# A change to a kernel

A Trainium2 kernel in Tile. Each change is traced through the code before it is run; then its result is given, and at the end why.

## The inputs

From the reference program:

~~~python
D_MODEL = 1024
BATCH = 1
SEQ = 2048
DEPTH = 1
CTX_LEN = 256
GRID_W = 64
EPS = 1e-6
NEG_INF = -1e30
GDN_HEADS = 4
GDN_DK = 128
GDN_DV = 128
GDN_QKV = GDN_HEADS * (2 * GDN_DK + GDN_DV)
GDN_WIDTH = GDN_HEADS * GDN_DV
SHORT_CONV = 5
CHUNK = 64
ATT_HEADS = 8
ATT_KV_HEADS = 2
ATT_GROUP = ATT_HEADS // ATT_KV_HEADS
ATT_HD = 64
ATT_WIDTH = ATT_HEADS * ATT_HD
ATT_KV_WIDTH = ATT_KV_HEADS * ATT_HD
WINDOW = 128
ATT_BLOCK = 128
ROPE_BASE = 10000.0
AXIS_DIM = ATT_HD // 2
STATE_SIZES = (GDN_QKV, 2 * GDN_HEADS, 2 * GDN_HEADS, ATT_KV_WIDTH, ATT_KV_WIDTH)
REST_SIZES = (GDN_WIDTH, ATT_WIDTH, ATT_WIDTH, D_MODEL, D_MODEL)
N_STATE = GDN_QKV + 4 * GDN_HEADS + 2 * ATT_KV_WIDTH
N_IN = N_STATE + GDN_WIDTH + 2 * ATT_WIDTH + 2 * D_MODEL
kernel_name = 'hybrid_gdn_swa_prefix_dit'
_drawn_inputs = setup_inputs
def setup_inputs(seed: int = 0) -> dict:
    key = jax.random.key(seed)
    ks = jax.random.split(key, 18)
    f32 = jnp.float32
    def nrm(k, shape, s):
        return jax.random.normal(k, shape, f32) * s
    x = nrm(ks[0], (BATCH, SEQ, D_MODEL), 1.0)
    c = nrm(ks[1], (BATCH, D_MODEL), 1.0)
    ctx = nrm(ks[2], (BATCH, CTX_LEN, D_MODEL), 1.0)
    c_ctx = nrm(ks[3], (D_MODEL,), 1.0)
    norm_w = 1.0 + nrm(ks[4], (DEPTH, D_MODEL), 0.02)
    w_mod = nrm(ks[5], (DEPTH, D_MODEL, 3 * D_MODEL), 0.5 * D_MODEL ** -0.5)
    b_mod = nrm(ks[6], (DEPTH, 3 * D_MODEL), 0.01)
    w_in = nrm(ks[7], (DEPTH, D_MODEL, N_IN), D_MODEL ** -0.5)
    conv_w = nrm(ks[8], (DEPTH, SHORT_CONV, GDN_QKV), SHORT_CONV ** -0.5)
    a_log = jnp.log(jax.random.uniform(ks[9], (DEPTH, 2, GDN_HEADS), f32, 1.0, 16.0))
    dt = jnp.exp(jax.random.uniform(ks[10], (DEPTH, 2, GDN_HEADS), f32, math.log(1e-3), math.log(1e-1)))
    dt_bias = dt + jnp.log(-jnp.expm1(-dt))
    gdn_norm_w = 1.0 + nrm(ks[11], (DEPTH, GDN_DV), 0.02)
    q_norm_w = 1.0 + nrm(ks[12], (DEPTH, ATT_HD), 0.02)
    k_norm_w = 1.0 + nrm(ks[13], (DEPTH, ATT_HD), 0.02)
    sink = nrm(ks[14], (DEPTH, ATT_HEADS), 0.5)
    w_proj_a = nrm(ks[15], (DEPTH, GDN_WIDTH, D_MODEL), GDN_WIDTH ** -0.5)
    w_proj_b = nrm(ks[16], (DEPTH, ATT_WIDTH, D_MODEL), ATT_WIDTH ** -0.5)
    w_out = nrm(ks[17], (DEPTH, D_MODEL, D_MODEL), D_MODEL ** -0.5)
    return {'x': x, 'c': c, 'ctx': ctx, 'c_ctx': c_ctx, 'norm_w': norm_w, 'w_mod': w_mod,
            'b_mod': b_mod, 'w_in': w_in, 'conv_w': conv_w, 'a_log': a_log, 'dt_bias': dt_bias,
            'gdn_norm_w': gdn_norm_w, 'q_norm_w': q_norm_w, 'k_norm_w': k_norm_w, 'sink': sink,
            'w_proj_a': w_proj_a, 'w_proj_b': w_proj_b, 'w_out': w_out}
def setup_inputs(seed=0):
    import zlib
    import numpy as np
    out = dict(_drawn_inputs(seed))
    spreads = {}
    factors = {'ctx': 7.737,
     'c_ctx': 3.769,
     'norm_w': 8.0,
     'b_mod': 8.0,
     'a_log': 3.843,
     'gdn_norm_w': 8.0,
     'q_norm_w': 8.0,
     'k_norm_w': 8.0,
     'sink': 8.0}
    for name, (base, spread) in spreads.items():
        noise = np.random.default_rng([zlib.crc32(name.encode()), seed]).standard_normal(out[name].shape)
        drawn = base * np.exp(spread * noise) if base else spread * noise
        out[name] = jnp.asarray(drawn.astype(out[name].dtype))
    for name, factor in factors.items():
        out[name] = (out[name] * factor).astype(out[name].dtype)
    return out
~~~

## The kernel

This version passes the check below. Parts that the changes do not touch are left out, as marked.

~~~python
from contextlib import ExitStack, nullcontext
import numpy as np
import concourse.bass as bass
import concourse.tile as tile
from concourse import mybir
F32 = mybir.dt.float32
F32R = mybir.dt.float32r
BF16 = mybir.dt.bfloat16
AF = mybir.ActivationFunctionType
ALU = mybir.AluOpType
AX = mybir.AxisListType
PSUM = bass.MemoryType.PSUM
DRAM = bass.MemoryType.DRAM
L, LC, D = 2048, 256, 1024
KT = D // 128
NB, NCB = L // 128, LC // 128
NC = NB + NCB
# ... lines 18 to 22 left out
def f32(ap):
    return ap.bitcast(F32)
def hybrid(tc, ins, out, dbg=None, upto=9):
    nc = tc.nc
    V, S, G, T = nc.vector, nc.scalar, nc.gpsimd, nc.tensor
# ... lines 28 to 30 left out
def _hybrid(ctx, tc, nc, V, S, G, T, ins, out, dbg, upto):
    dma = nc.sync.dma_start
# ... lines 33 to 38 left out
    def mem(tag):
        if dbg is not None:
            print("MEM", tag, tile.free_sbuf_bytes_per_partition(tc))
    def dump(name, t):
        if dbg is not None and name in dbg:
# ... lines 44 to 64 left out
    glo = pers.tile([128, NC, 8], F32R, name="glo")
    many = lambda nm, n, shape: [dscr(f"{nm}{i}", shape) for i in range(n)]
    Ksp = dscr("Ksp", [2, 2, 128, NC * 128])
    Vsp = dscr("Vsp", [NC, 128, 2, 128])
    Rsp = dscr("Rsp", [NC, 128, 256])
    Qsp = dscr("Qsp", [NB, 128, 8, 128])
    kTsp = dscr("kTsp", [H, 128, NC * 128])
    qTsp = dscr("qTsp", [H, 128, L])
    ksp = dscr("ksp", [NC, 128, H, 128])
    vsp = dscr("vsp", [NC, 128, H, 128])
    Dsp = dscr("Dsp", [NC, 128, H, 128])
    Nsp = [dscr(f"Nsp{d}", [NC, H, 2, 64, 64]) for d in range(2)]
    offsp = [dscr(f"offsp{d}", [NC, 64, H, 64]) for d in range(2)]
    QDsp = dscr("QDsp", [NB, 128, H, 128])
    brT = dscr("brT", [NC, 8, 128])
    Xset = [many(f"Xsp{d}_", 2, [8, H, 2, 64, 64]) for d in range(2)]
# ... lines 81 to 92 left out
    def hpool(name, groups):
        p = tc.tile_pool(name=name, bufs=1, side="right", reuse_waits="tile")
        hpools.append(p)
        p_ = p.__enter__()
# ... lines 97 to 104 left out
    pst = {"left": None, "right": None, "n": 0}
    def psum_phase(side, **banks):
        if pst[side]:
            pst[side][0].__exit__(None, None, None)
            pst[side] = None
        if banks:
            pst["n"] += 1
            pool = tc.tile_pool(name=f"ps{pst['n']}", bufs=1, space=PSUM, side=side, reuse_waits="tile")
            pst[side] = (pool, pool.__enter__(), banks)
            for tag, n in banks.items():
                pst[side][1].tile([128, 1024 if tag == "sc" else 512], F32, name=f"{tag}_", tag=tag, bufs=n)
    def psum(tag, shape, dt=F32, name=None):
        _, p, banks = pst["left" if tag in pst["left"][2] else "right"]
        return p.tile(shape, dt, name=name or tag, tag=tag, bufs=banks[tag])
    def acc(shape, dt=F32, name="acc"):
        return psum("acc", shape, dt, name)
    psum_phase("left", acc=3)
    psum_phase("right", hps=4, kt=1)
    def hsrc(c):
        if c < NCB:
            return hh[4][:, :, c * 128:c * 128 + 128], hl[4][:, :, c * 128:c * 128 + 128]
        b = c - NCB
        o = (b % 4) * 128
        return hh[b // 4][:, :, o:o + 128], hl[b // 4][:, :, o:o + 128]
    def scalars1():
        S.activation(al, al, AF.Exp)
        V.tensor_scalar(al, al, -1.0, None, op0=ALU.mult)
        sh = [128, NC, 8]
        S.activation(beta, bg[:, :, 0:8], AF.Exp, scale=-1.0)
        V.tensor_scalar(beta, beta, 1.0, None, op0=ALU.add)
# ... lines 135 to 137 left out
        V.tensor_tensor(xx, bg[:, :, 8:16], dtb.unsqueeze(1).to_broadcast(sh), op=ALU.add)
        S.activation(e, xx, AF.Abs)
        S.activation(e, e, AF.Exp, scale=-1.0)
        V.tensor_scalar(d, e, 2.0, None, op0=ALU.add)
        V.reciprocal(d, d)
        V.tensor_tensor(e, e, d, op=ALU.mult)
        V.tensor_tensor(d, e, e, op=ALU.mult)
        p = py.tile([128, 512], F32, name="spp", tag="cacc")[:, 0:144].rearrange("p (c n) -> p c n", n=8)
        V.memset(p, 1.0 / 17)
        for n in range(15, 0, -2):
            V.tensor_tensor(p, p, d, op=ALU.mult)
            V.tensor_scalar(p, p, 1.0 / n, None, op0=ALU.add)
        V.tensor_tensor(p, p, e, op=ALU.mult)
        V.tensor_scalar(xx, xx, 0.0, None, op0=ALU.max)
        V.scalar_tensor_tensor(p, p, 2.0, xx, op0=ALU.mult, op1=ALU.add)
        V.tensor_tensor(g, p, al.unsqueeze(1).to_broadcast(sh), op=ALU.mult)
        V.tensor_copy(ghi, g)
        V.tensor_tensor(glo, g, f32(ghi), op=ALU.subtract)
    def decays(pool, matr, c, le, ge):
        dps = psum("gps", [128, H, 128], name="dps")
        n = 0
        for d, m in ((0, le), (1, ge)):
            for gx in (ghi, glo):
# ... lines 161 to 164 left out
                else:
                    (G, V, V)[n].tensor_tensor(gm, f32(gx)[:, c, d * 4:d * 4 + 4].unsqueeze(2).to_broadcast([128, H, 128]),
                                               m.unsqueeze(1).to_broadcast([128, H, 128]), op=ALU.mult)
# ... lines 168 to 172 left out
    def mod_gate(pool, ones):
        for n in range(2):
            cs_ = slice(2 * D + n * 512, 2 * D + n * 512 + 512)
            gacc = pool.tile([128, 512], F32, name="gacc", bufs=1)
            for k in range(KT):
                wm = pool.tile([128, 512], F32, name="wmg", bufs=2)
                dma(wm, ins["w_mod"][0, k * 128:(k + 1) * 128, cs_])
                S.activation(wm if k else gacc, wm, AF.Copy, scale=silc[:, k, 0:1])
                if k:
                    G.tensor_tensor(gacc, gacc, wm, op=ALU.add)
                yield
            yield
# ... lines 185 to 187 left out
            dma(grow, ins["b_mod"][:, cs_])
            V.tensor_tensor(grow, gsum, grow, op=ALU.add)
            V.tensor_scalar(grow, grow, 0.5, None, op0=ALU.mult)
            dma(gsp[:, n * 512:n * 512 + 512], grow)
            yield
    def weights(src, kt, by_act=False):
        wh = wq.tile([128, KT, 128], F32R, name="wh")
        wl = wq.tile([128, KT, 128], F32R, name="wl")
        for k in range(0, kt, 4):
            wr = wq.tile([128, 4, 128], F32, name="wr", bufs=2)
            dma(wr, src[k * 128:(k + 4) * 128].rearrange("(k p) c -> p k c", p=128))
            if by_act:
                S.copy(wh[:, k:k + 4], wr)
            else:
                G.tensor_scalar(wh[:, k:k + 4], wr, 1.0, 1.0, op0=ALU.mult, op1=ALU.mult)
            V.tensor_tensor(wl[:, k:k + 4], wr, f32(wh[:, k:k + 4]), op=ALU.subtract)
        return wh, wl
    ORDER = [8, 9, 10, 11, 4, 5, 6, 7]
    if True:
        px_ = tc.tile_pool(name="p0x", bufs=6, reuse_waits="tile")
        px = px_.__enter__()
        pm_ = tc.tile_pool(name="p0m", bufs=1, side="right", reuse_waits="tile")
        pm = pm_.__enter__()
        rows = pm.tile([40, 128], F32, name="rows")
        for r, n, src in ((0, 8, ins["c"]), (8, 8, ins["c_ctx"].rearrange("(o n) -> o n", o=1)),
                          (16, 8, ins["norm_w"]), (24, 16, ins["b_mod"][:, 0:2 * D])):
# ... lines 214 to 221 left out
        S.activation(ct, cc_, AF.Tanh, scale=0.5)
        V.scalar_tensor_tensor(ct, ct, 1.0, cc_, op0=ALU.add, op1=ALU.mult)
        V.tensor_scalar(silc, ct, 0.5, None, op0=ALU.mult)
        sil4 = pm.tile([128, KT, 4], F32R, name="sil4")
        V.tensor_copy(sil4[:, :, 0:2], silc)
        V.tensor_tensor(sil4[:, :, 2:4], silc, f32(sil4[:, :, 0:2]), op=ALU.subtract)
        sel = pm.tile([4, 2], F32, name="sel")
        V.tensor_tensor(sel, ident[0:4, 0:2], ident[0:4, 2:4], op=ALU.add)
        def load_x(c):
            xt = px.tile([128, D], F32, name="xt")
            src = ins["ctx"][0, c * 128:(c + 1) * 128] if c < NCB else ins["x"][0, (c - NCB) * 128:(c - NCB + 1) * 128]
            dma(xt, src)
            return xt
        def norm_x(c, xt):
            ss = px.tile([128, 2], F32, name="ss")
            for j in range(2):
                junk = px.tile([128, 512], BF16, name="junk", bufs=1)
                xs = xt[:, j * 512:(j + 1) * 512]
                if j == 0:
                    S.activation(junk, xs, AF.Square, scale=D ** -0.5, accum_out=ss[:, j:j + 1])
                else:
                    junk2 = px.tile([128, 512], BF16, name="junk2", bufs=1)
                    V.scalar_tensor_tensor(junk2, xs, 1.0 / D, xs, op0=ALU.mult, op1=ALU.mult, accum_out=ss[:, j:j + 1])
            V.tensor_scalar(ss[:, 0:1], ss[:, 0:1], ss[:, 1:2], EPS, op0=ALU.add, op1=ALU.add)
            rsq(rstd[:, c:c + 1], ss[:, 0:1])
# ... lines 247 to 249 left out
        for j in range(2):
            mps = [psum("acc" if n == 0 else "hps", [4, 512], name=f"mps{n}") for n in range(2)]
            for k in range(KT):
                wm = pm.tile([128, D], F32, name="wm", bufs=7)
                wm_dma = dma(wm, ins["w_mod"][0, k * 128:(k + 1) * 128, j * D:j * D + D])
                wmh = pm.tile([128, D], F32R, name="wmh", bufs=2)
                wml = pm.tile([128, D], F32R, name="wml", bufs=2)
                S.copy(wmh, wm)
                V.tensor_tensor(wml, wm, f32(wmh), op=ALU.subtract)
# ... lines 259 to 262 left out
                if j == 0 and 2 <= k < 2 + NCB:
                    c = k - 2
                    pre.append(load_x(c))
                    norm_x(c, pre[c])
            mrow = pm.tile([4, D], F32, name="mrow", tag="wm", bufs=7)
            for n in range(2):
                (V.tensor_copy if n % 2 else S.copy)(mrow[:, n * 512:n * 512 + 512], mps[n])
# ... lines 270 to 273 left out
            V.tensor_tensor(mt, mtp, bm[:, j * 8:j * 8 + 8].unsqueeze(2).to_broadcast([128, 8, 2]), op=ALU.add)
            if j == 0:
                V.tensor_copy(modB, mt)
            else:
                V.scalar_tensor_tensor(modA, mt, 1.0, nw.unsqueeze(2).to_broadcast([128, KT, 2]), op0=ALU.add, op1=ALU.mult)
        def make_h(xts, hi, lo, cc):
            n = len(xts) * 128
            for k in range(0, KT, 2):
                h32 = px.tile([128, 2, 256], F32, name="h32", bufs=2)
                for i in range(2):
                    ps = psum("hps", [128, 512])
                    for j, xt in enumerate(xts):
# ... lines 286 to 288 left out
                G.tensor_scalar(hi[:, k:k + 2], h32[:, :, :n], 1.0, 1.0, op0=ALU.mult, op1=ALU.mult)
                V.tensor_tensor(lo[:, k:k + 2], h32[:, :, :n], f32(hi[:, k:k + 2]), op=ALU.subtract)
        pm_.__exit__(None, None, None)
        hpool("hB2", [3])
        hpool("hC", [4])
        pa_ = tc.tile_pool(name="p1a", bufs=2, side="right", reuse_waits="tile")
        pa = pa_.__enter__()
        pw_ = tc.tile_pool(name="p1w", bufs=1, side="right", reuse_waits="tile")
        pw = pw_.__enter__()
        make_h(pre, hh[4], hl[4], 1)
        def tm_weights(col, n):
            wh = pw.tile([128, KT, NST], F32R, name="wh", tag="wh")
            wl = pw.tile([128, KT, NST], F32R, name="wl", tag="wl")
            for k in range(KT):
                wr = pw.tile([128, NST], F32, name="wr", tag="wr", bufs=3)
                dma(wr[:, :n], w_in[k * 128:(k + 1) * 128, col:col + n])
                S.copy(wh[:, k, :n], wr[:, :n])
                V.tensor_tensor(wl[:, k, :n], wr[:, :n], f32(wh[:, k, :n]), op=ALU.subtract)
# ... lines 307 to 315 left out
        with tc.issue_after(wm_dma.ins):
            wh, wl = tm_weights(C_ST, NST)
        with tc.issue_after(wm_dma.ins):
            dma(al, ins["a_log"].rearrange("o d h -> o (d h)").to_broadcast([128, 8]))
            dma(dtb, ins["dt_bias"].rearrange("o d h -> o (d h)").to_broadcast([128, 8]))
        def norm_w(pool, nm):
            wn = pool.tile([128, 2, 64], F32, name="wn", bufs=1)
            with tc.issue_after(wm_dma.ins):
                dma(wn[:, 0], ins[nm].to_broadcast([128, 64]))
            x, y = (wn[:, j].rearrange("p (a h f) -> p a h f", a=2, h=2) for j in range(2))
            G.tensor_copy(y[:, :, 0], x[:, :, 1])
            G.tensor_copy(y[:, :, 1], x[:, :, 0])
            return wn
        def qk_norm_rope(pool, bufs, ps, nh, c, wn):
            ps = ps.rearrange("p (h d) -> p h d", d=64)
            sq = pool.tile([128, 4, 64], F32, name="sq", tag="sq", bufs=bufs)
            S.activation(sq[:, :nh], ps, AF.Square)
            ss = pool.tile([128, 4], F32, name="ssn", bufs=bufs)
            V.tensor_reduce(ss[:, :nh], sq[:, :nh], axis=AX.X, op=ALU.add)
            V.tensor_scalar(ss[:, :nh], ss[:, :nh], 1.0 / 64, EPS, op0=ALU.mult, op1=ALU.add)
            rsq(ss[:, :nh], ss[:, :nh])
            xn = pool.tile([128, 4, 64], F32, name="xn", bufs=bufs)[:, :nh]
            V.tensor_tensor(xn, ps, ss[:, :nh].unsqueeze(2).to_broadcast([128, nh, 64]), op=ALU.mult)
            y = xn
            if c < NCB:
                V.tensor_tensor(y, xn, wn[:, 0].unsqueeze(1).to_broadcast([128, nh, 64]), op=ALU.mult)
                return y
            cw = pool.tile([128, 2, 64], F32, name="cw", bufs=bufs)
            with tc.issue_after(wm_dma.ins):
                dma(cw, ins["k_rope"][(c - NCB) * 128:(c - NCB + 1) * 128])
            G.tensor_tensor(cw, cw, wn, op=ALU.mult)
            t2 = pool.tile([128, 4, 64], F32, name="t2", tag="sq", bufs=bufs)[:, :nh]
            halves = lambda t: t.rearrange("p h (a b f) -> p h a b f", a=2, b=2)
            sw = cw[:, 1].rearrange("p (a b f) -> p a b f", a=2, b=2)
            for b in range(2):
                V.tensor_tensor(halves(t2)[:, :, :, b], halves(xn)[:, :, :, 1 - b],
                                sw[:, :, b].unsqueeze(1).to_broadcast([128, nh, 2, 16]), op=ALU.mult)
            G.tensor_tensor(y, xn, cw[:, 0].unsqueeze(1).to_broadcast([128, nh, 64]), op=ALU.mult)
            V.tensor_tensor(y, y, t2, op=ALU.add)
            return y
        def state_pair(c, pss):
            raw = pa.tile([128, 2, 256], F32, name="raw")
            for i, ps in enumerate(pss):
# ... lines 359 to 403 stand in the diff
                        T.transpose(kt[:, h, x], kh[:, h, x].rearrange("p r d -> p (r d)"), identr)
                ks = pb.tile([128, 2, 2, 128], F32, name="ks", tag="o")
                S.copy(ks, f32(kt))
                dma(Ksp[:, :, :, (c + i) * 128:(c + i + 1) * 128].rearrange("h x p t -> p h x t"), ks)
            yield
        def q_block(pool, c, hv, ps, wn):
            y = qk_norm_rope(pool, 2, ps, 4, c, wn)
            qh = pb.tile([128, 4, 2, 64], F32R, name="qh", tag="st")
            S.copy(qh[:, :, 0], y)
            V.tensor_tensor(qh[:, :, 1], y, f32(qh[:, :, 0]), op=ALU.subtract)
            kt = psum("zt", [128, 4, 128], F32R)
            for h in range(4):
                T.transpose(kt[:, h], qh[:, h].rearrange("p x d -> p (x d)"), identr)
            qs = pb.tile([128, 4, 128], F32, name="qs", tag="o")
            S.copy(qs, f32(kt))
            adma(Qsp[c - NCB, :, hv * 4:hv * 4 + 4], qs)
        mem("p1a")
        state_pair(0, [tm_dense(c, wh, wl, NST) for c in range(NCB)])
        for gi in range(8):
            xts = []
            for j in range(2):
                c = NCB + gi * 2 + j
                with tc.issue_after(wm_dma.ins):
                    xts.append(load_x(c))
                norm_x(c, xts[j])
            o = gi % 2 * 256
            make_h(xts, hh[gi // 2][:, :, o:o + 256], hl[gi // 2][:, :, o:o + 256], 0)
            if gi == 7:
                px_.__exit__(None, None, None)
                wq_ = tc.tile_pool(name="wts", bufs=2, reuse_waits="tile")
                wq = wq_.__enter__()
            c = NCB + gi * 2
            state_pair(c, [tm_dense(c + j, wh, wl, NST) for j in range(2)])
        first_w = weights(w_in[:, ORDER[0] * 128:ORDER[0] * 128 + 128], KT)
        pw_.__exit__(None, None, None)
        pa_.__exit__(None, None, None)
    mem("after p1a")
    pers2_ = tc.tile_pool(name="pers2", bufs=1)
    pers2 = pers2_.__enter__()
    mats = pers2.tile([128, 5, 128], F32, name="mats")
    dma(mats, ins["k_mats"][1:6].rearrange("m p c -> p m c"))
    le, ge, gt, lt, ones = (mats[:, j] for j in range(5))
    br = pers2.tile([128, NC, 8], F32, name="br")
    brs = pers2.tile([128, NC, 8], F32, name="brs")
    npre = pers2.tile([128, NC, 8], F32, name="npre")
    suf = pers2.tile([128, NC, 8], F32, name="suf")
    tot = pers2.tile([128, NC, 8], F32, name="tot")
    ssk = pers2.tile([128, NC, H], F32, name="ssk")
    rk2 = pers2.tile([128, NC, H], F32, name="rk2")
    rin = pers2.tile([128, NC, H], F32, name="rin")
    alpha = pers2.tile([128, NB, H], F32, name="alpha")
    cw = pers2.tile([128, 12, 5], F32, name="cw")
# ... lines 456 to 461 left out
    def scalars2(pool):
        for d in range(2):
            V.tensor_tensor(br[:, :, d * 4:d * 4 + 4], beta[:, :, d * 4:d * 4 + 4], rk2, op=ALU.mult)
        for d in range(2):
            gd = g[:, :, d * 4:d * 4 + 4]
            for m, dst in (((le, ge)[d], npre), ((gt, lt)[d], suf), (ones, tot)):
                ps = psum("gps", [128, NC, 4])
# ... lines 469 to 471 left out
        V.tensor_tensor(brs, br, suf, op=ALU.mult)
# ... lines 473 to 478 left out
    psum_phase("right", zt=3, gps=2)
    ev_ = tc.tile_pool(name="ev", bufs=2, reuse_waits="tile")
    ev = ev_.__enter__()
    py_ = tc.tile_pool(name="p1y", bufs=2, reuse_waits="tile")
    py = py_.__enter__()
    pb_ = tc.tile_pool(name="p1b", bufs=2, reuse_waits="tile")
    pb = pb_.__enter__()
    for t in range(5):
        dma(cw[:, :, t], ins["conv_w"][0, t].rearrange("(m p) -> p m", p=128))
    last_conv = [None]
    def conv(y, m, n):
        a = py.tile([128, 512], F32, name="cacc")[:, :n]
        S.activation(a, y[:, 0:n], AF.Copy, scale=cw[:, m, 0:1])
        for t in range(1, 5):
            V.scalar_tensor_tensor(a, y[:, t:t + n], cw[:, m, t:t + 1], a, op0=ALU.mult, op1=ALU.add)
        S.activation(y[:, 0:n], a, AF.Tanh, scale=0.5)
        last_conv[0] = V.scalar_tensor_tensor(a, y[:, 0:n], 1.0, a, op0=ALU.add, op1=ALU.mult)
        return a
    def decay_of(h, c0, nn):
        dt = pb.tile([128, 4, 128], F32, name="dtl", bufs=1)[:, :nn]
# ... lines 499 to 505 left out
    def finish(m, z, c0, n):
        h = m % 4
        nn = n // 128
        b0 = c0 - NCB
# ... lines 510 to 520 left out
        if m < 8:
            dt = decay_of(h, c0, nn)
            for j in range(nn):
                junk = pb.tile([128, 128], BF16, name="junk", bufs=1)
                dst = ssk[:, c0 + j, h:h + 1] if m >= 4 else alpha[:, b0 + j, h:h + 1]
                S.activation(junk, ps[:, j], AF.Square, accum_out=dst)
# ... lines 527 to 535 left out
        if m >= 4:
            st = pb.tile([128, 4, 128], F32, name="st")[:, :nn]
            S.copy(st, ps[:, :nn])
            spill((ksp if m < 8 else vsp)[c0:c0 + nn, :, h], st)
        if 4 <= m < 8:
# ... lines 541 to 544 left out
            S.copy(pt, pps[:, :nn])
            spill_blocks(0, pt, c0, nn, h)
    def qkv(order, after, w=None, beside=()):
        w = w or weights(w_in[:, order[0] * 128:order[0] * 128 + 128], KT)
        beside = iter(beside)
        for mi, m in enumerate(order):
            segs = [(hh[4], hl[4], 0, LC)] if m >= 4 else []
            segs += [(hh[gi], hl[gi], NCB + gi * 4, 512) for gi in range(4)]
            ys = []
            for si, (xh, xl, c0, n) in enumerate(segs):
                ps = acc([128, 512], name="lps")[:, :n]
                fm_dense(ps, w, xh, xl)
                y = py.tile([128, 516], F32, name="y", bufs=4)
                S.copy(y[:, 2:2 + n], ps)
                if c0 <= NCB:
                    V.memset(y[:, 0:2], 0.0)
                else:
                    V.tensor_copy(y[:, 0:2], ys[-1][0][:, 512:514])
                    V.tensor_copy(ys[-1][0][:, 514:516], y[:, 2:4])
                if c0 == 0 or c0 == NCB + 12:
                    V.memset(y[:, n + 2:n + 4], 0.0)
                ys.append((y, c0, n))
                if si == 1:
                    nxt = order[mi + 1] if mi + 1 < len(order) else after
                    wnext = None if nxt is None else weights(w_in[:, nxt * 128:nxt * 128 + 128], KT)
                if si == len(segs) - 1:
                    w = wnext
                    done = [ys[-2], ys[-1]]
                elif c0 > NCB or c0 == 0:
                    done = [ys[-1 if c0 == 0 else -2]]
                else:
                    done = []
                for y_, c_, n_ in done:
                    finish(m, conv(y_, m, n_), c_, n_)
                next(beside, None)
            if 4 <= m < 8:
                sk = ssk[:, :, m % 4]
                G.tensor_scalar(sk, sk, 4 * EPS, 1.0, op0=ALU.add, op1=ALU.mult)
                V.reciprocal(rk2[:, :, m % 4], sk)
                rsq(rin[:, :, m % 4], sk, 1)
            if m < 4:
                aq = alpha[:, :, m]
                G.tensor_scalar(aq, aq, 4 * EPS, 1.0, op0=ALU.add, op1=ALU.mult)
# ... lines 588 to 617 stand in the diff
            col = C_QB + hv * 256
            for k in range(0, KT, 2):
                wr = wq.tile([128, 2, 256], F32, name="wrq", tag="wr")
                dma(wr, w_in[k * 128:(k + 2) * 128, col:col + 256].rearrange("(k p) c -> p k c", p=128))
                G.tensor_scalar(wh[:, k:k + 2], wr, 1.0, 1.0, op0=ALU.mult, op1=ALU.mult)
                V.tensor_tensor(wl[:, k:k + 2], wr, f32(wh[:, k:k + 2]), op=ALU.subtract)
# ... lines 624 to 630 stand in the diff
        for _ in jobs:
            pass
    bs_ = tc.tile_pool(name="base", bufs=1, side="right", reuse_waits="tile")
    bs = bs_.__enter__()
    def runs(chunks):
        out = []
        for i, c in enumerate(chunks):
            if out and c == out[-1][1] + out[-1][2]:
                out[-1][2] += 1
            else:
                out.append([i, c, 1])
        return out
    def base(si, npool, pool, fr, bk):
        n = 8 * len(fr)
        h1 = max(32, n)
        N = npool.tile([128, 64, 64], F32, name="N")
        nb = npool.tile([128, 64], F32, name="nb")
        if n < h1:
            G.memset(N[0:h1], 0.0)
            G.memset(nb[0:h1], 0.0)
        for d, chunks in ((0, fr), (1, bk)):
            for i0, c, k in runs(chunks):
                p0 = d * h1 + i0 * 8
                dma(nb[p0:p0 + 8 * k], brT[c:c + k, d * 4:d * 4 + 4].rearrange("c h (b t) -> c (h b) t", b=2))
                dma(N[p0:p0 + 8 * k], Nsp[d][c:c + k].rearrange("c h b r i -> (c h b) r i"))
        for q in range(4):
            r, w = slice(q * 16, q * 16 + 16), q * 16 + 16
            V.tensor_tensor(N[0:h1, r, 0:w], N[0:h1, r, 0:w],
                            nb[0:h1, 0:w].unsqueeze(1).to_broadcast([h1, 16, w]), op=ALU.mult)
            V.tensor_tensor(N[h1:h1 + n, r, 0:w], N[h1:h1 + n, r, 0:w],
                            nb[h1:h1 + n, r].unsqueeze(2).to_broadcast([n, 16, w]), op=ALU.mult)
        yield 9
        A = N[0:h1 + n]
        for m in range(1, 63):
# ... lines 665 to 667 left out
            V.tensor_tensor(tv, A[:, m + 1:, m].unsqueeze(2).to_broadcast([h1 + n, r, m]),
                            A[:, m, 0:m].unsqueeze(1).to_broadcast([h1 + n, r, m]), op=ALU.mult)
            V.tensor_tensor(A[:, m + 1:, 0:m], A[:, m + 1:, 0:m], tv, op=ALU.add)
            yield 2 * (65 + 1.04 * r * m) / 1e3
        for q in range(4):
            r, w = slice(q * 16, q * 16 + 16), 64 - q * 16
            G.affine_select(A[:, r, q * 16:], A[:, r, q * 16:], pattern=[[1, 16], [-1, w]], base=0,
                            channel_multiplier=0, compare_op=ALU.is_gt, fill=0.0)
        V.memset(A.rearrange("p r c -> p (r c)")[:, ::65], 1.0)
        for d, chunks in ((0, fr), (1, bk)):
            p0 = d * h1
            dma(Xset[d][si].rearrange("c h b r j -> (c h b) (r j)"), N[p0:p0 + n].rearrange("p r j -> p (r j)"))
            for ci, c in enumerate(chunks):
                Xsp[d][c] = Xset[d][si][ci]
        yield 1
    def base4(fr, bk):
# ... lines 684 to 688 left out
        G.memset(nb[0:32], 1.0)
        G.memset(nc_, 1.0)
# ... lines 691 to 694 left out
        G.memset(X, 0.0)
        for q in range(4):
            G.memset(X[q * 32:q * 32 + 32].rearrange("p r s -> p (r s)")[:, 16 * q:16 * q + 976:65], 1.0)
        yield
        for q in range(4):
            r, w = slice(q * 16, q * 16 + 16), q * 16 + 16
            V.tensor_tensor(N[0:32, r, 0:w], N[0:32, r, 0:w], nc_[:, 0:w].unsqueeze(1).to_broadcast([32, 16, w]), op=ALU.mult)
            V.tensor_tensor(N[0:32, r, 0:w], N[0:32, r, 0:w], nb[0:32, r].unsqueeze(2).to_broadcast([32, 16, w]), op=ALU.mult)
        for q in range(1, 4):
            dma(N[q * 32:q * 32 + 32], N[0:32])
        yield
        for m in range(63):
            r, n = 63 - m, m // 4 + 1
            tv = tmp[:, :r * n].rearrange("p (r s) -> p r s", s=n)
            V.tensor_tensor(tv, N[:, m + 1:, m].unsqueeze(2).to_broadcast([128, r, n]),
                            X[:, m, 0:n].unsqueeze(1).to_broadcast([128, r, n]), op=ALU.mult)
            V.tensor_tensor(X[:, m + 1:, 0:n], X[:, m + 1:, 0:n], tv, op=ALU.add)
            if m % 6 == 5:
                yield
        for d, chunks in ((0, fr), (1, bk)):
            for ci, c in enumerate(chunks):
# ... lines 716 to 718 left out
        yield
# ... lines 720 to 724 left out
    def rest_run(ev, job, m, gi):
# ... lines 726 to 729 left out
        S.activation(t, ps, AF.Tanh, scale=0.5)
        if m < 8:
            V.scalar_tensor_tensor(t, t, 1.0, ps, op0=ALU.add, op1=ALU.mult)
# ... lines 733 to 736 left out
    LAT = lambda *cs: [NCB + c for c in cs]
    mem("p1b q")
    pb_.__exit__(None, None, None)
    py_.__exit__(None, None, None)
    psum_phase("right", mg0=1, mg1=1, og=1, gd0=1, gd1=1)
    def gates(ms, gis, beside=(), by_act=False):
        beside = iter(beside)
        job = rest(ev, ms[0], by_act)
        for i, m in enumerate(ms):
            for j, gi in enumerate(gis):
                rest_run(ev, job, m, gi)
                if j == 0:
                    nxt = rest(ev, ms[i + 1], by_act) if i + 1 < len(ms) else None
                    next(beside, None)
            job = nxt
    bs2_ = tc.tile_pool(name="base2", bufs=1, reuse_waits="tile")
    bs2 = bs2_.__enter__()
    with tc.tile_pool(name="gate", bufs=1, reuse_waits="tile") as gp:
        gates(list(range(24)), (2, 3), mod_gate(gp, ones), by_act=True)
    LAST = (LAT(14, 15), LAT(0, 1))
    for si, (fr, bk, np_) in enumerate((([0, 1] + LAT(*range(0, 6)), [0, 1] + LAT(*range(10, 16)), bs),
                                        (LAT(*range(6, 14)), LAT(*range(2, 10)), bs2))):
        with tc.issue_after(last_conv[0].ins):
            for _ in base(si, np_, bs2, fr, bk):
                pass
    last_base = base4(*LAST)
    next(last_base)
    mem("r1a")
    bs_.__exit__(None, None, None)
    hpools.pop().__exit__(None, None, None)
    hpools.pop().__exit__(None, None, None)
# ... lines 768 to 770 left out
    def att_consts(pool):
# ... lines 772 to 774 left out
        vc = pool.tile([128, NCB, 2, 128], F32R, name="vc")
        dma(f32(vc), Vsp[0:NCB].rearrange("c p h x -> p c h x"))
        band = pool.tile([128, 9, 128], F32, name="band", bufs=1)
        G.memset(band, 0.0)
        for j, m in ((0, 6), (2, 7), (5, 6)):
            dma(band[:, j], ins["k_mats"][m])
        band = band.rearrange("p b k -> p (b k)")
        sk = pool.tile([128, 2, 8], F32, name="sk")
        dma(sk[:, 0], ins["sink"].to_broadcast([128, 8]))
        V.tensor_scalar(sk[:, 1], sk[:, 0], -1.0, None, op0=ALU.mult)
        return kc, vc, sk, band
    def attention(pool, big, blocks, cc):
        kc, vc, sk, band = cc
        def queries(n):
# ... lines 789 to 791 left out
            t0 = (NCB + lo_b) * 128
# ... lines 793 to 798 left out
            dma(f32(vw[:, :nw_]), Vsp[NCB + lo_b:NCB + hi_b + 1].rearrange("c p h x -> p c h x"))
            return kw, vw, qT, nw_
        def scores(n, kv, qq):
# ... lines 802 to 805 left out
            for h in range(4):
                ps = psum("sc", [128, 1024])
                o = 512 - W
                hd = kv * 4 + h
                q = qT[:, hd]
                T.matmul(ps[:, o:512], lhsT=q, rhs=kw[:, kv, 0, :W], start=True, stop=False)
                T.matmul(ps[:, o:512], lhsT=q, rhs=kw[:, kv, 1, :W], start=False, stop=True)
                T.matmul(ps[:, 512:768], lhsT=q, rhs=kc[:, kv, 0], start=True, stop=False)
                T.matmul(ps[:, 512:768], lhsT=q, rhs=kc[:, kv, 1], start=False, stop=True)
                s_ = p[:, h, :W + 256]
                b0 = 128 if n == 0 else 640 if n == NB - 1 else 0
                V.tensor_tensor_reduce(s_, ps[:, o:768], band[:, b0:b0 + W + 256], -0.125, sk[:, 1, hd:hd + 1],
                                       ALU.add, ALU.min, sm[:, h, 1:2])
                S.activation(s_, s_, AF.Exp, scale=-1.0, bias=sm[:, h, 1:2], accum_out=sm[:, h, 2:3])
            es = pool.tile([128, 4], F32, name="es")
            V.tensor_tensor(es, sm[:, :, 1], sk[:, 0, kv * 4:kv * 4 + 4], op=ALU.add)
            S.activation(es, es, AF.Exp)
            V.tensor_tensor(es, es, sm[:, :, 2], op=ALU.add)
            V.tensor_scalar(es, es, 2.0, None, op0=ALU.mult)
            V.reciprocal(sm[:, :, 3], es)
            for h in range(4):
                G.tensor_scalar(p[:, h, :W + 256], p[:, h, :W + 256], sm[:, h, 3:4], 1.0, op0=ALU.mult, op1=ALU.mult)
            return p
        def weighted(n, kv, qq, p):
            kw, vw, qT, nw_ = qq
            szb = pool.tile([64, 4, 128], F32, name="szb", bufs=1)
            gate = lambda t: t[n // 4][kv * 2:kv * 2 + 2, :, n % 4 * 128:n % 4 * 128 + 128].rearrange(
# ... lines 833 to 835 left out
            nk = nw_ + NCB
            for kb in range(nk):
# ... lines 838 to 841 left out
                S.copy(ph, pt)
                pl = pool.tile([128, 4, 128], F32R, name="pl")
                V.tensor_tensor(pl, pt, f32(ph), op=ALU.subtract)
                v = vw[:, kb, kv] if kb < nw_ else vc[:, kb - nw_, kv]
                T.matmul(av, lhsT=v, rhs=ph, start=kb == 0, stop=False)
                last = T.matmul(av, lhsT=v, rhs=pl, start=False, stop=kb == nk - 1)
            units_done.append(last.ins)
            t = pool.tile([64, 4, 128], F32, name="avt", bufs=1)
            S.copy(t, av[64:128])
            V.tensor_tensor(t, av[0:64], t, op=ALU.add)
            G.tensor_tensor(t, t, szb, op=ALU.mult)
            dma(gate(ybsp), t)
        units = [(n, kv) for n in blocks for kv in range(2)]
        qs, pr = {}, {}
        def start(i):
            n, kv = units[i]
            if n not in qs:
                qs[n] = queries(n)
            pr[i] = scores(n, kv, qs[n])
# ... lines 861 to 863 left out
        for i, (n, kv) in enumerate(units):
            if i + AHEAD < len(units):
                start(i + AHEAD)
            weighted(n, kv, qs[n], pr.pop(i))
    def in_step(products):
        first = None
        for h in range(H):
            for p in products:
                with tc.issue_after(first.ins) if first else nullcontext():
                    i = p(h)
                first = i
    def merge(pool, cs):
        hs = range(H)
        Xs, offs, tp = [], [], []
        for d, c in enumerate(cs):
            X = pool.tile([128, H, 128], F32, name=f"mx{d}", bufs=2)
            G.memset(X, 0.0)
            if c in LAST[d]:
                x4 = pool.tile([128, 4, H, 16], F32, name="x4")
                for b in range(2):
# ... lines 884 to 886 left out
                    G.tensor_copy(X[bs_, :, bs_].rearrange("p h (s q) -> p h s q", q=4),
# ... lines 888 to 893 left out
            Xs.append(X)
            offs.append(off)
        for d in range(2):
# ... lines 897 to 902 left out
            tp.append(tps)
        brb = [br[:, c, d * 4:d * 4 + 4].unsqueeze(2).to_broadcast([128, H, 64]) for d, c in enumerate(cs)]
        y0, y1 = offs[0], pool.tile([128, H, 64], F32, name="my1")
        W, X = pool.tile([128, H, 128], F32, name="mw", bufs=2), Xs[1]
        S.copy(W, tp[0])
# ... lines 908 to 914 left out
        S.copy(y1[0:64], yps[1][64:128, :, 0:64])
# ... lines 916 to 926 left out
        V.tensor_scalar(gw, gw, 0.5, None, op0=ALU.mult)
        al2 = pool.tile([128, NB, H], F32, name="al2")
        V.tensor_tensor(al2, alpha, alpha, op=ALU.mult)
        V.tensor_scalar(al2, al2, 1.0 / 128, None, op0=ALU.mult)
        return gw, al2
    def finalize(pool, b, o, cs, d):
        gw, al2 = cs
        ss = pool.tile([128, H], F32, name="fss", bufs=2)
# ... lines 935 to 938 left out
        G.tensor_scalar(ss, ss, EPS, 1.0, op0=ALU.add, op1=ALU.mult)
        rsq(ss, ss)
        G.tensor_tensor(ss, ss, alpha[:, b], op=ALU.mult)
        V.tensor_tensor(o, o, ss.unsqueeze(2).to_broadcast([128, H, 128]), op=ALU.mult)
# ... lines 943 to 1050 left out
    with tc.tile_pool(name="scan", bufs=1, side="right", reuse_waits="tile") as scp:
        scl_ = tc.tile_pool(name="scan2", bufs=1, reuse_waits="tile")
# ... lines 1053 to 1117 left out
    al_ = tc.tile_pool(name="attl", bufs=2, reuse_waits="tile")
    al = al_.__enter__()
    ar_ = tc.tile_pool(name="attr", bufs=2, side="right", reuse_waits="tile")
# ... lines 1121 to 1124 left out
    halves = proj_w()
    with tc.tile_pool(name="proj", bufs=2, reuse_waits="tile") as pj:
# ... lines 1127 to 1140 left out
    with tc.tile_pool(name="p4r", bufs=2, side="right", reuse_waits="tile") as pr4, \
            tc.tile_pool(name="p4", bufs=2, reuse_waits="tile") as p4:
        halves = [2 * gi + j for gi in (1, 2, 0, 3) for j in range(2)]
# ... lines 1144 to 1154 left out
        with tc.high_priority(tc.cur_priority - p_last):
            yy = load_half(0)
            for k in range(KT):
                if k < NWO:
                    pool = pr4 if k < 2 else p4
                    woh.append(pool.tile([128, D], F32R, name=f"woh{k}", bufs=1))
                    wol.append(pool.tile([128, D], F32R, name=f"wol{k}", bufs=1))
# ... lines 1162 to 1239 left out
~~~

## The check

Each version is built for the chip and then run in the instruction-level simulator with its race detector on. The run must end, and the outputs must be finite and agree with the reference within bounds. A version can fail by a data race, a semaphore race, a deadlock, NaN or inf, wrong values, a read of memory that it has not written, or a refusal by the build. The simulator fills memory that was never written with NaN and refuses most reads of bytes that still belong to an earlier tile. Tile gives a tile its slot at its first write; tiles of one tag take their slots in the order in which the code first writes them, while other ready work may be reordered; a deadlock over slots is found when the kernel is built.

## Change 1, to the kernel above

~~~diff
--- before.py
+++ after.py
@@ -359,45 +359,51 @@
                 S.copy(bg[:, c + i], ps[:, 0:16])
                 S.copy(raw[:, i], ps[:, 16:272])
             dma(Rsp[c:c + 2].rearrange("c p x -> p c x"), raw)
-        def key_pair(pool, c, wn):
-            raw = pool.tile([128, 2, 256], F32, name="raw")
-            dma(raw, Rsp[c:c + 2].rearrange("c p x -> p c x"))
-            cw = pool.tile([128, 2, 2, 64], F32, name="kcw")
-            if c >= NCB:
-                dma(cw, ins["k_rope"][(c - NCB) * 128:(c - NCB + 2) * 128].rearrange("(c p) x d -> p c x d", p=128))
-                G.tensor_tensor(cw, cw, wn.unsqueeze(1).to_broadcast([128, 2, 2, 64]), op=ALU.mult)
-            pv = raw[:, :, 128:256].rearrange("p c (h d) -> p c h d", d=64)
+        def key_pair(pool, c, wk):
+            raw = Rsp[c:c + 2].rearrange("c p (x h d) -> x p c h d", x=2, h=2)
+            rk, rv = (pool.tile([128, 2, 2, 64], F32, name=nm, tag="xn") for nm in ("rk", "rv"))
+            dma(rk, raw[0])
+            dma(rv, raw[1])
+            cws = []
+            for i in range(2 if c >= NCB else 0):
+                cw = pool.tile([128, 2, 64], F32, name="cw")
+                dma(cw, ins["k_rope"][(c + i - NCB) * 128:(c + i - NCB + 1) * 128])
+                hf = lambda t: t.rearrange("p (a h f) -> p a h f", a=2, h=2)
+                G.tensor_tensor(cw[:, 0], cw[:, 0], wk, op=ALU.mult)
+                for x in range(2):
+                    G.tensor_tensor(hf(cw[:, 1])[:, :, x], hf(cw[:, 1])[:, :, x], hf(wk)[:, :, 1 - x], op=ALU.mult)
+                cws.append(cw)
             vst = pb.tile([128, 2, 2, 2, 64], F32R, name="vst", tag="st")
-            S.copy(vst[:, :, :, 0], pv)
-            V.tensor_tensor(vst[:, :, :, 1], pv, f32(vst[:, :, :, 0]), op=ALU.subtract)
+            S.copy(vst[:, :, :, 0], rv)
+            V.tensor_tensor(vst[:, :, :, 1], rv, f32(vst[:, :, :, 0]), op=ALU.subtract)
             dma(Vsp[c:c + 2].rearrange("c p h x -> p c (h x)"), f32(vst.rearrange("p c h x d -> p c (h x d)")))
-            xk = raw[:, :, 0:128].rearrange("p c (h d) -> p c h d", d=64)
-            sq = pool.tile([128, 2, 2, 64], F32, name="sq", tag="sq")
-            S.activation(sq, xk, AF.Square)
-            ss = pool.tile([128, 4], F32, name="ssn")
+            sq = pool.tile([128, 2, 2, 64], F32, name="ksq", tag="sq")
+            S.activation(sq, rk, AF.Square)
+            ss = pool.tile([128, 4], F32, name="kss", tag="ssn")
             V.tensor_reduce(ss, sq.rearrange("p c h d -> p (c h) d"), axis=AX.X, op=ALU.add)
             V.tensor_scalar(ss, ss, 1.0 / 64, EPS, op0=ALU.mult, op1=ALU.add)
             rsq(ss, ss)
-            V.tensor_tensor(xk, xk, ss.rearrange("p (c h) -> p c h", c=2).unsqueeze(3).to_broadcast([128, 2, 2, 64]),
+            V.tensor_tensor(rk, rk, ss.rearrange("p (c h) -> p c h", c=2).unsqueeze(3).to_broadcast([128, 2, 2, 64]),
                             op=ALU.mult)
             yield
             if c < NCB:
-                V.tensor_tensor(xk, xk, wn[:, 0].unsqueeze(1).unsqueeze(1).to_broadcast([128, 2, 2, 64]), op=ALU.mult)
+                V.tensor_tensor(rk, rk, wk.unsqueeze(1).unsqueeze(1).to_broadcast([128, 2, 2, 64]), op=ALU.mult)
             else:
-                t2 = pool.tile([128, 2, 2, 64], F32, name="t2", tag="sq")
-                for i in range(2):
+                t2 = pool.tile([128, 2, 2, 64], F32, name="kt2", tag="sq")
+                for i, cw in enumerate(cws):
                     halves = lambda t: t[:, i].rearrange("p h (a b f) -> p h a b f", a=2, b=2)
-                    sw = cw[:, i, 1].rearrange("p (a b f) -> p a b f", a=2, b=2)
-                    for b in range(2):
-                        V.tensor_tensor(halves(t2)[:, :, :, b], halves(xk)[:, :, :, 1 - b],
-                                        sw[:, :, b].unsqueeze(1).to_broadcast([128, 2, 2, 16]), op=ALU.mult)
-                G.tensor_tensor(xk, xk, cw[:, :, 0].unsqueeze(2).to_broadcast([128, 2, 2, 64]), op=ALU.mult)
-                V.tensor_tensor(xk, xk, t2, op=ALU.add)
+                    sw = cw[:, 1].rearrange("p (a b f) -> p a b f", a=2, b=2)
+                    for x in range(2):
+                        V.tensor_tensor(halves(t2)[:, :, :, x], halves(rk)[:, :, :, 1 - x],
+                                        sw[:, :, x].unsqueeze(1).to_broadcast([128, 2, 2, 16]), op=ALU.mult)
+                for i, cw in enumerate(cws):
+                    G.tensor_tensor(rk[:, i], rk[:, i], cw[:, 0].unsqueeze(1).to_broadcast([128, 2, 64]), op=ALU.mult)
+                V.tensor_tensor(rk, rk, t2, op=ALU.add)
             for i in range(2):
                 kh = pb.tile([128, 2, 2, 2, 64], F32R, name="kh", tag="st")
-                S.copy(kh[:, :, 0], xk[:, i].unsqueeze(2).to_broadcast([128, 2, 2, 64]))
-                V.tensor_tensor(kh[:, :, 1, 0], xk[:, i], f32(kh[:, :, 0, 0]), op=ALU.subtract)
-                V.tensor_copy(kh[:, :, 1, 1], f32(kh[:, :, 1, 0]))
+                S.copy(kh[:, :, 0], rk[:, i].unsqueeze(2).to_broadcast([128, 2, 2, 64]))
+                V.tensor_tensor(kh[:, :, 1, 0], rk[:, i], f32(kh[:, :, 0, 0]), op=ALU.subtract)
+                S.copy(kh[:, :, 1, 1], f32(kh[:, :, 1, 0]))
                 kt = psum("zt", [128, 2, 2, 128], F32R, name="kt")
                 for h in range(2):
                     for x in range(2):
@@ -588,30 +594,25 @@
                 rsq(aq, aq)
                 G.tensor_scalar(aq, aq, 0.5 * 128 ** -0.5, 1.0, op0=ALU.mult, op1=ALU.mult)
     mem("p1b")
-    def beside_kv():
-        dc_ = tc.tile_pool(name="decay", bufs=1, side="right", reuse_waits="tile")
-        dc = dc_.__enter__()
+    dc_ = tc.tile_pool(name="decay", bufs=1, side="right", reuse_waits="tile")
+    dc = dc_.__enter__()
+    def all_decays():
         matr = ev.tile([128, 4, 128], F32R, name="matr", tag="rt")[:, 0:2]
         V.tensor_copy(matr, mats[:, 2:4])
         scalars1()
         for c in range(NC):
             decays(dc, matr, c, le, ge)
             yield
-        dc_.__exit__(None, None, None)
-        with tc.tile_pool(name="keys", bufs=1, side="right", reuse_waits="tile") as kp:
-            wn = norm_w(kp, "k_norm_w")
-            for c in range(0, NC, 2):
-                for _ in key_pair(kp, c, wn):
-                    yield
-            mem("p1b kv")
-    jobs = beside_kv()
-    qkv(ORDER, None, first_w, jobs)
-    for _ in jobs:
-        pass
+    qkv(ORDER, None, first_w, all_decays())
     scalars2(pb)
+    mem("p1b kv")
+    dc_.__exit__(None, None, None)
     hpools.pop().__exit__(None, None, None)
     def q_pass(pool):
+        wk = pool.tile([128, 64], F32, name="wk", bufs=1)
+        dma(wk, ins["k_norm_w"].to_broadcast([128, 64]))
         wn = norm_w(pool, "q_norm_w")
+        keys = (step for c in range(0, NC, 2) for step in key_pair(pool, c, wk))
         for hv in range(2):
             wh = pool.tile([128, KT, 256], F32R, name="qwh", bufs=1)
             wl = pool.tile([128, KT, 256], F32R, name="qwl", bufs=1)
@@ -624,7 +625,10 @@
             for c in range(NCB, NC):
                 q_block(pool, c, hv, tm_dense(c, wh, wl, 256), wn)
                 if c % 2 == 1:
+                    next(keys, None)
                     yield
+        for _ in keys:
+            yield
     with tc.tile_pool(name="q_pass", bufs=2, side="right", reuse_waits="tile") as pq:
         jobs = q_pass(pq)
         qkv([0, 1, 2, 3], None, None, jobs)
~~~

### Trace

1. The diff, in order.
   - `key_pair`: one `raw` tile becomes `rk`, `rv` ([128,2,2,64], tag "xn"). `kcw` becomes two [128,2,64] tiles named "cw". `ksq` and `kt2` go to tag "sq", `kss` to tag "ssn". One copy into `kh` moves from V to S.
   - `beside_kv` becomes `all_decays`. The "keys" pool goes, and the "decay" pool stays open until after `scalars2`.
   - `q_pass` gains `wk` and a `keys` generator, advanced once after each odd `c` and drained at the end. `key_pair` now allocates from the "q_pass" pool (bufs=2).

2. Loads. `raw = Rsp[c:c + 2].rearrange("c p (x h d) -> x p c h d", x=2, h=2)`: 256 = 2·2·64, so `raw[0]` is columns 0-127 (keys) and `raw[1]` columns 128-255 (values), as [128,2,2,64]. The old slices were 0:128 and 128:256. `Rsp` is written by `state_pair` well before. Same bytes, same meaning.

3. Rotary weights. Old: `wn` held the norm weight in row 0 and its half-swapped copy in row 1, via `G.tensor_copy(y[:, :, 0], x[:, :, 1])`. New: `hf(cw[:, 1])[:, :, x]` times `hf(wk)[:, :, 1 - x]`, shapes [128,2,16] on both sides. The swap is carried by `1 - x`, so the values agree. The operands are SBUF float32, so GpSimd is not touching PSUM. `wk` is written by `dma(wk, ins["k_norm_w"].to_broadcast([128, 64]))` before the first `next(keys, None)`.

4. Remaining arithmetic. `vst` is split from `rv`; `rk` is normalised, then multiplied by `wk` for `c < NCB`. `S.copy(kh[:, :, 1, 1], f32(kh[:, :, 1, 0]))` reads what V wrote to `kh[:, :, 1, 0]`. It is now a cross-engine dependency, which the framework tracks through the tile. Every quarter of `kh` is still filled before the transposes. No wrong value appears here.

5. Decays. `qkv(ORDER, ...)` calls `next(beside, None)` once per segment: 8 orders × 5 segments = 40, while `all_decays` yields 18 times. Does `scalars2` run before the decays are finished? 40 exceeds 18, so the generator is exhausted first. `dc_` is opened above the `hpools` on the right side and closed before `hpools.pop()`, so the stack order holds.

6. Interleaving in `q_pass`. `key_pair` yields twice: after `rk` is normalised, and at its end. In hv=0 the pairs of q_blocks are c = 2,3; 4,5; 6,7; 8,9; and so on.
   - After c=3: key pair 0, first half. `c < NCB`, so `cws` is empty.
   - After c=5: pair 0, second half.
   - After c=7: pair 2, first half, where `c >= NCB` holds (2 ≥ 2).
   - Then q_blocks 8 and 9 are written.
   - After c=9: pair 2, second half.
   So two q_blocks stand between the halves of every key pair interleaved in this loop.

7. Tag "xn", two slots. Do the q_blocks between halves find a slot while `rk` lives on? Pair 2 takes slots for `rk` and `rv`. `rv` has its last readers in the first half (`S.copy` and the V subtraction into `vst`), so its slot comes free. `xn` of block 8 can take it, is read into `qh`, and is released; `xn` of block 9 can follow in the same slot. One slot is tight, but as slots are given from those that are free it moves. Tag "ssn": `kss` is dead at the yield. Tag "sq": `ksq` is dead after the reduce. Those three leave room.

8. Tag "cw". `qk_norm_rope` has `cw = pool.tile([128, 2, 64], F32, name="cw", bufs=bufs)` with bufs=2 from `q_block`. `key_pair` has `cw = pool.tile([128, 2, 64], F32, name="cw")` in the same pool, default bufs=2. The name gives one shared tag with two slots. In pair 2's first half the loop `for i in range(2 if c >= NCB else 0)` writes two tiles and keeps both in `cws`. After the yield they are read by the `kt2` products (`sw = cw[:, 1]`) and by `G.tensor_tensor(rk[:, i], rk[:, i], cw[:, 0]...)`. Both slots are therefore held from the first half to the second.

9. Who needs a "cw" slot in between? Block 8: `c = 8 >= NCB`, so `dma(cw, ins["k_rope"]...)` is its tile's first write. Both slots belong to pair 2's tiles, so it waits for one of them to be released. Could pair 2's second half run ahead of block 8 and release them, since other ready work may be reordered? Its operands `rk` and `cws` are ready. Its first instruction, however, is the first write of `kt2`, tag "sq". The code writes that tag in the order: `ksq` (pair 2), `sq` and `t2` of block 8, `sq` and `t2` of block 9, then `kt2`. Tiles of one tag are first written in that order, so `kt2` cannot overtake block 8's `t2`.

10. Does block 8's `t2` need block 8's `cw`? `V.tensor_tensor(halves(t2)[:, :, :, b], halves(xn)[:, :, :, 1 - b], sw[:, :, b]...)` with `sw = cw[:, 1]`: yes. The circle is then:
   - block 8's `cw` load waits for the release of a pair-2 `cw`;
   - each pair-2 `cw` is read by the `kt2` products, the first of which begins `kt2`;
   - the first write of `kt2` comes after block 8's first write of `t2`;
   - that write reads block 8's `cw`.
   Can the `G.tensor_tensor` on `rk` go first and release a tile? It overwrites `rk`, which the `kt2` products read earlier, and each `cw` tile is read by those products anyway. Nothing opens the circle.

11. Does tag "st" offer a way round? Order: `vst`, `qh` of 8, `qh` of 9, `kh`. `qh` of 8 reads `y`, which also depends on block 8's `cw`, so `kh` waits behind it as well: a second chain on the same circle.

12. Other places. Space: the removed "keys" pool and the changed tags move a few KiB, and the total cannot be formed from the printed lines. PSUM tag "zt" has three banks; `kt` is released by `S.copy(ks, f32(kt))`. The drain loop `for _ in keys` has no q_blocks between halves and is harmless. `Ksp`, `Vsp` are read only in attention, later.

13. Weighing. The arithmetic, loads and pool nesting hold. The two `cw` tiles kept over a yield take the whole "cw" tag, and the "sq" order keeps their last readers behind a block that needs that tag. It follows from slot counts and write order alone, on every schedule, and would be met while the kernel is built. A deadlock over slots is the forecast.

Verdict before the run: it deadlocks (chance of passing: 4 in 100).

### Result

The version deadlocked.

~~~text
DeadlockException: Deadlock detected!
Tile cw_5167 (needed by I-5168, InstDMACopy from kernel.py::345) is waiting for a slot of tag 'cw' (without tag= or offset=, a tile's tag is its name) of pool 'q_pass' (bufs=2); all of that tag's slots are held by cw_5015, cw_5020.
Tile wrq_6106 (needed by I-6107, InstDMACopy from kernel.py::622) is waiting for a slot of tag 'wr' of pool 'wts' (bufs=2); all of that tag's slots are held by wrq_6098, wrq_6102.
Tile qwh_6096 (needed by I-6100, InstTensorScalarPtr from kernel.py::623) is waiting for a slot of tag 'qwh' (without tag= or offset=, a tile's tag is its name) of pool 'q_pass' (bufs=1); all of that tag's slots are held by qwh_4505.
Tile dtl_5684 (needed by I-5685, InstDMACopy from kernel.py::505) is waiting for a slot of tag 'dtl' (without tag= or offset=, a tile's tag is its name) of pool 'p1b' (bufs=1); all of that tag's slots are held by dtl_5485.
Tile lps_5430 (needed by I-5431, InstMatmult from kernel.py::465) is waiting for a slot of tag 'acc' of pool 'ps1' (bufs=3); all of that tag's slots are held by tmps_5186, tmps_5301, tmps_5353.
If the tiles on a line above must be live at the same time, raise bufs= for their tag or give some of them another tag.
  line 1240, in kernel: with tile.TileContext(nc, schedule_with_timeline_sim=True) as tc:
~~~

## Trying a fix

Steps 8 to 10 found it: cw_5167, loaded at line 345 in `qk_norm_rope`, lacks a "cw" slot in "q_pass" (bufs=2), because `cws` holds cw_5015 and cw_5020 over the yield. Loading them after the yield cures it without extra space; a separate tag would add some.

~~~diff
--- before.py
+++ after.py
@@ -365,13 +365,4 @@
             dma(rk, raw[0])
             dma(rv, raw[1])
-            cws = []
-            for i in range(2 if c >= NCB else 0):
-                cw = pool.tile([128, 2, 64], F32, name="cw")
-                dma(cw, ins["k_rope"][(c + i - NCB) * 128:(c + i - NCB + 1) * 128])
-                hf = lambda t: t.rearrange("p (a h f) -> p a h f", a=2, h=2)
-                G.tensor_tensor(cw[:, 0], cw[:, 0], wk, op=ALU.mult)
-                for x in range(2):
-                    G.tensor_tensor(hf(cw[:, 1])[:, :, x], hf(cw[:, 1])[:, :, x], hf(wk)[:, :, 1 - x], op=ALU.mult)
-                cws.append(cw)
             vst = pb.tile([128, 2, 2, 2, 64], F32R, name="vst", tag="st")
             S.copy(vst[:, :, :, 0], rv)
@@ -390,4 +381,13 @@
                 V.tensor_tensor(rk, rk, wk.unsqueeze(1).unsqueeze(1).to_broadcast([128, 2, 2, 64]), op=ALU.mult)
             else:
+                cws = []
+                for i in range(2):
+                    cw = pool.tile([128, 2, 64], F32, name="cw")
+                    dma(cw, ins["k_rope"][(c + i - NCB) * 128:(c + i - NCB + 1) * 128])
+                    hf = lambda t: t.rearrange("p (a h f) -> p a h f", a=2, h=2)
+                    G.tensor_tensor(cw[:, 0], cw[:, 0], wk, op=ALU.mult)
+                    for x in range(2):
+                        G.tensor_tensor(hf(cw[:, 1])[:, :, x], hf(cw[:, 1])[:, :, x], hf(wk)[:, :, 1 - x], op=ALU.mult)
+                    cws.append(cw)
                 t2 = pool.tile([128, 2, 2, 64], F32, name="kt2", tag="sq")
                 for i, cw in enumerate(cws):
~~~

Both rotary tiles are now written and last read between two blocks, so "cw" needs two slots at most. Only `rk` outlives the middle yield in "q_pass"; it leaves one "xn" slot, which blocks can use in turn. The patch adds no bytes and leaves the arithmetic alone. The remaining risk is a fault that the deadlock hid: a slot of a left-out tile. Chance of passing: 86 in 100.

The patched version passed the check.

The pass confirms that moving the loads cures the fault; the patched version was not run on a chip. Both hunks form one move. It gives up loading and weighting a pair's rotary tiles before the pause. "Only `rk` outlives the middle yield in "q_pass"" is false: `wk`, `wn`, `qwh` and `qwl` live on too, under tags of their own. No other printed place needs mending.

## Why change 1 failed

The rule that decides the case is the check's: tiles of one tag are first written in code order, and a tile gets its slot at its first write. Slots held over a `yield` therefore stay held if their last readers must wait behind code that needs them. Before the change, `key_pair` had its own "keys" pool and a `kcw` tile, so it shared no "cw" or "sq" slot with `q_block`.

On a chip. The build stops while the instructions are being ordered, so no program exists and nothing reaches a chip.

The trace in hindsight. Steps 8 to 10 decided it. The message confirms the full "cw" tag and its holders; the "sq" order keeping `kt2` behind block 8's `t2` it does not print.

Step 11 is false in "a second chain on the same circle": the last readers of pair 2's `cw` are the `G.tensor_tensor` calls on `rk`, written before `kh`, so a delayed `kh` holds no "cw" slot.

Step 12 left the space open. The patched version still keeps `rk` across the middle `yield` and adds no tile, and it passed: one "xn" slot is enough for the blocks, and the space suffices there. No second fault showed.

To carry over. When a generator that pauses with live tiles is moved into a pool shared with the code run during the pause, count each shared tag's slots held across the `yield`, and check whether their last readers must wait, for data or by the first-write order of a tag, behind that code.
